# A change to a kernel

A Trainium2 kernel in raw Bass. Each change is traced through the code before it is run; then its result is given, and at the end why.

## The inputs

From the reference program:

~~~python
D_MODEL = 1024
BATCH = 1
SEQ = 256
DEPTH = 2
N_MIXERS = 2
N_ATTN_LAYERS = (DEPTH + 1) // 2
N_HGRN_LAYERS = DEPTH // 2
ATT_HEADS = 16
ATT_HEAD_DIM = 64
ATT_KV_HEADS = 2
Q_LORA_RANK = 256
IDX_HEADS = 8
IDX_DIM = 128
INDEX_TOPK = 256
Q_BLOCK = 128
ATT_KV_DIM = ATT_KV_HEADS * ATT_HEAD_DIM
ATT_IN_DIM = Q_LORA_RANK + 2 * ATT_KV_DIM + IDX_DIM + IDX_HEADS
HGRN_EXPAND = 128
HGRN_HEADS = D_MODEL // HGRN_EXPAND
HGRN_F_DIM = HGRN_HEADS * HGRN_EXPAND
HGRN_V_DIM = D_MODEL // HGRN_HEADS
HGRN_CHUNK = 64
HGRN_IN_DIM = 2 * HGRN_F_DIM + D_MODEL + D_MODEL
D_FF = -(-8 * D_MODEL // (3 * 256)) * 256
ROPE_THETA = 500000.0
ATT_ROT_DIM = ATT_HEAD_DIM // 4
IDX_ROT_DIM = IDX_DIM // 4
DEEPNORM_ALPHA = (2 * DEPTH) ** 0.25
DEEPNORM_BETA = (8 * DEPTH) ** -0.25
LN_EPS = 1e-5
RMS_EPS = 1e-6
DEPTH_2 = 1
CHUNK = 64
GLA_HEADS = 4
GLA_DK = 128
GLA_DV = 256
GLA_LOWRANK = 16
GLA_GATE_TEMP = 16.0
MLA_HEADS = 8
MLA_Q_LORA = 384
MLA_KV_LORA = 256
MLA_NOPE = 128
def setup_inputs(seed=0):
    out = dict(first_inputs(seed))
    for name, value in second_inputs(seed + 1).items():
        if name != "x":
            out[name + "_2"] = value
    return out
def setup_inputs(seed=0):
    import zlib
    import numpy as np
    out = dict(_drawn_inputs(seed))
    spreads = {}
    factors = {'att_g_cq': 7.5,
     'att_g_ik': 7.673,
     'att_b_ik': 8.0,
     'hgrn_g_norm': 7.647,
     'gla_norm_2': 27.536,
     'q_norm_2': 8.0,
     'kv_norm_2': 8.0,
     'b_gate_2': 8.0,
     'post_mix_norm_2': 3.307,
     'pre_ffn_norm_2': 3.423,
     'post_ffn_norm_2': 17.106,
     'b_a2_2': 3.976}
    for name, (base, spread) in spreads.items():
        noise = np.random.default_rng([zlib.crc32(name.encode()), seed]).standard_normal(out[name].shape)
        drawn = base * np.exp(spread * noise) if base else spread * noise
        out[name] = __import__('jax').numpy.asarray(drawn.astype(out[name].dtype))
    for name, factor in factors.items():
        out[name] = (out[name] * factor).astype(out[name].dtype)
    return out
~~~

## The kernel

This version passes the check below. Parts that the changes do not touch are left out, as marked.

~~~python
import math
import numpy as np
import concourse.bass as bass
from concourse import mybir
from contextlib import ExitStack
F32 = mybir.dt.float32
F32R = mybir.dt.float32r
BF16 = mybir.dt.bfloat16
I32 = mybir.dt.int32
ALU = mybir.AluOpType
ACT = mybir.ActivationFunctionType
AX = mybir.AxisListType
# ... lines 13 to 32 left out
NOT_CAUSAL, TAKEN = -3.0e38, -3.3e38
# ... lines 34 to 39 left out
SCRATCH, LINE = 8192, 512
TW = 2048
ROW = TW + 128
class Signal:
    def __init__(self, sem):
        self.sem, self.n, self.read = sem, 0, {}
    def up(self, k=1):
        self.n += k
        return k
    def now(self):
        return self.n
    def due(self, engine, k=1):
        self.read[id(engine)] = self.read.get(id(engine), 0) + k
        return self.read[id(engine)]
    def seen(self, engine):
        return self.read.get(id(engine), 0)
    def skip(self, engine, k):
        self.read[id(engine)] = self.read.get(id(engine), 0) + k
# ... lines 58 to 138 left out
def build(nc, A, out, marks):
    ctx = ExitStack()
    at = [SCRATCH + 128]
    with ctx:
        def sb(name, shape, dt=F32):
            at[0] = -(-(at[0] + math.prod(shape[1:]) * (2 if dt == BF16 else 4)) // 32) * 32
# ... lines 145 to 147 left out
        def until_line(offset):
            gap = (offset - at[0]) % LINE
            if gap:
                sb("gap%d" % at[0], [P, gap // 4])
# ... lines 152 to 176 left out
        small = sb("small", [P, 128])
# ... lines 178 to 191 left out
        def cut(at, *shape):
            n = math.prod(shape)
            assert at + n <= ARENA
            ap = arena[:, at:at + n]
# ... lines 196 to 201 left out
            return ap
        NREST = GLR + QL2 + KVL2 + MR
        above = 2 * NF * T
        r = cut(above, KD, T)
        silu_g, hp = cut(above, 2, 2, 256), cut(above + 1024, 2, 2, 256)
        gain = [cut(above + 2048 + i * D, D) for i in range(4)]
        hs = cut(2 * D, 2, D)
        q, iq = cut(0, 2, D), cut(2048, 2, D)
        qt, iqt = cut(4096, KD, T), cut(6144, KD, T)
        kr = cut(8192, 2, 256)
        kd = cut(8704, 2, KVH, 2, HD)
        kpad = cut(9216, KVH, 2, T)
        cq, cqt = cut(10240, 2, 256), cut(10752, 2, T)
        relus = cut(11264, IH, P), cut(0, IH, T)
        x_raw = cut(0, KD, T)
        dw = cut(13984, 2 * IH, P)
        score = cut(12800, 3 * P)
        top8 = cut(13184, 2, 8)
        wi = cut(13200, 2, IH)
        lg = [cut(at, 2, 3 * P) for at in (13216, 13984, 12288)]
        pts = cut(14752, 2, 2, 3 * P)
        kit, kis = cut(16288, T), cut(16544, 2, P)
        tmp = cut(16800, 4, 256)
        causal = cut(17824, P)
        pos_i, pos_t = small[:, 126:128].bitcast(I32), trig_t[:, 0, :].bitcast(I32)
        ang24 = cut(12544, 2, 48)
        row_i, col_i, xor_i = (cut(13312 + j * CH, CH).bitcast(I32) for j in range(3))
        row_f, col_f, apart, far, ge = (*(cut(13504 + j * CH, CH) for j in range(4)), cut(13760, 6, CH))
        hv, hgate = cut(0, 2, D), cut(2048, 4, 2, T)
        LEV = 2 * 2 * T
        lev = cut(4096, 8 * LEV + T)
        hq, sig = cut(12544, 3, 2 * T), cut(14080, 2, 2 * T)
        masked_a = cut(15360, 2, len(MASKED) * CH)
        at_h = cut(16256, 2, 3, P)
        o_sq = cut(17024, 4, P)
        evens = [cut(15104, T), cut(17536, P)]
        lb, one_lb, lb_x = small[:, 84:92], small[:, 92:100], small[:, 100:124]
        gates, sg, gv = cut(0, 16, T), cut(4096, KD, T), cut(6144, 2, D)
        gq, gk, gb = cut(8192, GH, T), cut(9216, GH, T), cut(10240, GH, T)
        kdec, tk = cut(11264, GH, T), cut(12288, 2, NREST)
        gqh = cut(13728, 3, GH, T)
        z, nz = cut(11264, GH * T), cut(13728, GH * T)
        at_g = cut(16800, 2, 3 * P)
        ha, fl = sbias[0:GLR, 0:T], sbias[:, T:T + 24].rearrange("p (h f) -> p h f", h=GH)
        g_sq, g_rs, g_tmp = cut(9216, 2, 512), cut(10240, 2, T), cut(10752, 512)
        kx, krot = cut(17568, 2, 2, P), cut(17568, 2, T)
        qn, kn, vm, rr = cut(6144, KD, T), cut(8192, KD, T), cut(10240, 2, D), cut(13728, 4, T)
        rs = cut(14752, 2, 2, T)
        lgm = [cut(14752 + 768 * i, 2, 3 * P) for i in range(3)]
        kp = cut(4096, 2, T)
        ptm, otm = cut(17568, 2, 2, 3 * P), cut(12288, 2, 2, T)
        ps = ctx.enter_context(nc.psum_tensor("ps", [P, 8, 512], F32))
        x_in, pos_in, c_in, stored = sem("x_in"), sem("pos_in"), sem("c_in"), sem("stored")
        late_in = sem("late_in")
        xt_in = sem("xt_in")
        stage_in = [sem(f"stage_in{s}") for s in range(RING)]
        hi_done, lo_done, used = sem("hi_done"), sem("lo_done"), sem("used")
        act_step, dve_step, pool_step = Signal(sem("act_step")), Signal(sem("dve_step")), Signal(sem("pool_step"))
        def signals(names):
            return [Signal(sem(n)) for n in names.split()]
        consts, reduced, xt_ps, xt_done, xh_done, x_ready, nh_done, nx_ready = signals(
            "consts reduced xt_ps xt_done xh_done x_ready nh_done nx_ready")
        gains_in = sem("gains_in")
        y0_ps, y1_ps, var_ready, rs_ready, xn_ready, x2_ready, h2_ready = signals(
            "y0_ps y1_ps var_ready rs_ready xn_ready x2_ready h2_ready")
        gu_ps, tp_ps, hh_done, v0_ps = signals("gu_ps tp_ps hh_done v0_ps")
        numbers, trig_done, reduced_t, trig_t_done = signals("numbers trig_done reduced_t trig_t_done")
        first_hi, first_lo = signals("first_hi first_lo")
        QUARTER = TW // 4
        cqh_done, sq_done, ss_ps, rs_cq, iq_ps, iq_done, q_ps, q1_rot, q1_done, kr_done, kis_ready, k_rot = signals(
            "cqh_done sq_done ss_ps rs_cq iq_ps iq_done q_ps q1_rot q1_done kr_done kis_ready k_rot")
        kd_ps, kpad_done, score_ps, scored, dw_ready = signals("kd_ps kpad_done score_ps scored dw_ready")
        ki_var, ki_rstd, cq_ready, kd_ready, kt_ps, kt_ready = signals(
            "ki_var ki_rstd cq_ready kd_ready kt_ps kt_ready")
        iq_rot, iqt_ps, iqt_done, ix_ps, relu_done, q_copied, taken, best = signals(
            "iq_rot iqt_ps iqt_done ix_ps relu_done q_copied taken best")
        q_rot, qt_ps, qt_done, sel_done = signals("q_rot qt_ps qt_done sel_done")
        lg_ps, lg_free, nmx_ready, p_ready, pn_ready, pt_ps, pts_done, ot_ps, oh_done = signals(
            "lg_ps lg_free nmx_ready p_ready pn_ready pt_ps pts_done ot_ps oh_done")
        s_done, h_mul, h_ready = signals("s_done h_mul h_ready")
        lb_in, lb_exp, hg_v, f_sig, x_sig, x_done, squared, hg_rs, normed = signals(
            "lb_in lb_exp hg_v f_sig x_sig x_done squared hg_rs normed")
        based, grown, carried, levels_ps, cross_ready, masked_ready, at_summed, at_ready, av_ps = signals(
            "based grown carried levels_ps cross_ready masked_ready at_summed at_ready av_ps")
        b2_d, b2_a, ha_ps, ha_done, z_ps, z_done, nz_done, sp_done, gb_done, kdec_e, gqh_done, gates_done = signals(
            "b2_d b2_a ha_ps ha_done z_ps z_done nz_done sp_done gb_done kdec_e gqh_done gates_done")
        ga_ps, ga_at, go_ps, go_sq, go_mean, go_rs, ya_done, g_normed = signals(
            "ga_ps ga_at go_ps go_sq go_mean go_rs ya_done g_normed")
        lat_scaled, kx_done, lat_ps, lat_hi, lat_lo, krot_done, kp_done, kn_ps, m_a, m_d = signals(
            "lat_scaled kx_done lat_ps lat_hi lat_lo krot_done kp_done kn_ps m_a m_d")
        ml_ps, ml_read, mx_done, mp_done, mt_ps, mt_done, mo_ps, mo_done, mf_ps, oh_up, ol_up = signals(
            "ml_ps ml_read mx_done mp_done mt_ps mt_done mo_ps mo_done mf_ps oh_up ol_up")
        FIRST = dict(marks)
        t_wo, t_ffn0, t_hi, t_hx, t_hwo, t_ffn1 = (FIRST[k] for k in ("wo", "ffn0", "hi", "hx", "hwo", "ffn1"))
        t_rest, t_gv, t_gq, t_gk, t_gg, t_gate, t_uq, t_ukv, t_gwo, t_mwo, t_out, t_ffn2 = (FIRST[k] for k in (
            "rest", "gv", "gq", "gk", "gg", "gate", "uq", "ukv", "gwo", "mwo", "out", "ffn2"))
        stationary = {0, *(t_hx + i for i, (x, j) in enumerate(HX) if x != "g"), *range(t_gq, t_ukv), *range(t_gwo, t_out),
                      *(base + f for base in (t_ffn0, t_ffn1, t_ffn2) for f in range(2 * BY_TOKEN, NF))}
        moving = {1, 3, *(t_hx + i for i, (x, j) in enumerate(HX) if x == "g"), *range(t_rest, t_gq)}
        SHIFT = [16 if n in stationary else 48 if n in moving else 0 for n in range(FIRST["end"])]
        tiles = range(FIRST["end"])
        KQ = QL2 // P
        HR = MR // 2
        come = [16 * (n // RING + 1) for n in tiles]
        def load(sp, n):
            if n >= RING:
                sp.wait_ge(used, n - RING + 1)
            if n == 1:
                sp.dma_start(tile_of(stage, 1, 0, KD * IW), A["tiles"][1, :, 0:KD * IW]).then_inc(stage_in[1], 16)
                return
            sp.dma_start(tile_of(stage, n), A["tiles"][n]).then_inc(stage_in[ring(n)], 16)
        def ring(n):
            return n % RING
        def hi(act, n):
            act.wait_ge(stage_in[ring(n)], come[n])
            part = (0, KD * IW if n == 1 else TW)
            nc.scalar.activation(tile_of(wh, n, *part), tile_of(stage, n, *part), ACT.Copy).then_inc(hi_done, 1)
        def lo(pool, n):
            pool.wait_ge(hi_done, n + 1)
            nc.gpsimd.tensor_tensor(tile_of(wl, n), tile_of(stage, n), tile_of(wh, n).bitcast(F32), ALU.subtract
            ).then_inc(lo_done, 1)
        his = [1]
        def hi_until(act, n):
            while his[0] <= min(n, len(tiles) - 1):
                hi(act, his[0])
                his[0] += 1
        V = nc.vector
        mm = nc.tensor.matmul
        def mm3(out_, lhs, rhs, start, stop, skip=False):
            (lh, ll), (rh, rl) = lhs, rhs
            mm(out_, lh, rh, start=start, stop=False, skip_group_check=skip)
            mm(out_, lh, rl, start=False, stop=False, skip_group_check=skip)
            return mm(out_, ll, rh, start=False, stop=stop, skip_group_check=skip)
        def low_ready(pe, n):
            if n == 1:
                pe.wait_ge(first_lo.sem, 5)
            else:
                pe.wait_ge(lo_done, n - 1)
        def tile_a(pe, n, b, kt=KD, width=256, m_cols=(0, 128), x0=0, done=True, fresh=None, src=None, only=None):
            low_ready(pe, n)
            high, low = src or (xh, xl)
            for m, c in enumerate(m_cols):
                if only not in (None, m):
                    continue
                for k in range(kt):
                    o = k * width + c
                    if fresh and m == 0 and k % 2 == 0:
                        pe.wait_ge(fresh.sem, fresh.due(pe))
                    last = mm3(ps[:, b + m // 2, m % 2 * T:(m % 2 + 1) * T],
                               (tile_of(wh, n, o, o + P), tile_of(wl, n, o, o + P)), (high[:, x0 + k, :], low[:, x0 + k, :]),
                               k == 0, k == kt - 1)
            if done:
                last.then_inc(used, 1)
            return last
        def tile_b(pe, n, outs, kt=KD, width=256, cols=256, done=True, fresh=None):
            low_ready(pe, n)
# ... lines 358 to 368 left out
        def rows_t(pe, n, t, bank, k_hi, k_lo, start, stop, src=None, halves=(0, 1)):
# ... lines 370 to 372 left out
            for c in halves:
                for k in range(2):
                    o = k * D + c * 512
                    last = mm3(ps[:, bank + c, :], (high[:, k_hi + k, x], low[:, k_lo + k, x]),
                               (tile_of(wh, n, o, o + 512), tile_of(wl, n, o, o + 512)), start and k == 0, stop and k == 1, skip=True)
            return last
        def setup_pool(pool):
# ... lines 380 to 393 left out
            nc.gpsimd.memset(causal, 3.4e38).then_inc(pool_step.sem, pool_step.up())
# ... lines 395 to 421 left out
        def reduce_angles(dve, x, n, y, width):
            for c in range(2):
                cols = slice(c * width, (c + 1) * width)
                last = V.tensor_scalar(n[:, cols], x[:, cols], 1 / (2 * math.pi), 0.0 if c else 0.25, ALU.mult, ALU.add)
            step(dve, last)
            step(dve, V.tensor_scalar(n, n, MAGIC, MAGIC, ALU.add, ALU.subtract))
            for part in TURN:
                step(dve, V.scalar_tensor_tensor(out=y if part is TURN[-1] else x, in0=n, scalar=-part, in1=x,
                                                 op0=ALU.mult, op1=ALU.add))
            step(dve, V.tensor_scalar(y[:, 0:width], y[:, 0:width], math.pi / 2, None, ALU.add))
# ... lines 432 to 456 left out
        def setup_dve2(dve):
# ... lines 458 to 474 left out
            for x in (apart, row_f):
                V.tensor_scalar(far, x, float(CH), float(-CH), ALU.is_ge, ALU.mult).then_inc(dve_step.sem, dve_step.up())
                dve.wait_ge(dve_step.sem, dve_step.now())
                V.tensor_tensor(x, x, far, ALU.add).then_inc(dve_step.sem, dve_step.up())
# ... lines 479 to 493 left out
            V.tensor_tensor(top, lb_x[:, 0:8], lb_x[:, 8:16], ALU.add).then_inc(dve_step.sem, dve_step.up())
# ... lines 495 to 501 left out
            V.tensor_tensor(lb, lb_x[:, 0:8], lb_x[:, 8:16], ALU.add).then_inc(dve_step.sem, dve_step.up())
# ... lines 503 to 505 left out
            V.tensor_scalar(one_lb, lb, -1.0, 1.0, ALU.mult, ALU.add).then_inc(dve_step.sem, dve_step.up())
# ... lines 507 to 530 left out
        def rope(engine, step, done, scratch, x, cs, heads, half):
# ... lines 532 to 540 left out
            engine.tensor_tensor(up, m[2], m[3], ALU.add).then_inc(done.sem, done.up())
            engine.wait_ge(done.sem, done.now())
        def rope_ps(dve, done, x, cos, sin, half, to, m_ps, m_sb, scale=None):
            lo_, up = x[..., 0:half], x[..., half:2 * half]
            def times(out_, y, c):
                if scale is None:
                    return V.tensor_tensor(out_, y, c, ALU.mult)
                return V.scalar_tensor_tensor(out=out_, in0=y, scalar=scale, in1=c, op0=ALU.mult, op1=ALU.mult)
# ... lines 549 to 553 left out
            V.tensor_tensor(to[..., half:2 * half], m_ps[1], m_sb[1], ALU.add).then_inc(done.sem, done.up())
# ... lines 555 to 632 left out
                if h % 4 == 0:
                    pe.wait_ge(iqt_done.sem, iqt_done.due(pe))
                last = mm(ps[:, late[h // 2], h % 2 * T:(h % 2 + 1) * T], iqt[:, h, P:T], kit, start=True, stop=True)
                if h % 2:
                    last.then_inc(ix_ps.sem, ix_ps.up())
            index_turn(0)
            weigh(1, 0, T)
            pe.wait_ge(iqt_done.sem, iqt_done.due(pe, 2))
            for h in range(IH):
                last = mm(ps[:, 4 + h // 4, h % 4 * P:(h % 4 + 1) * P], iqt[:, h, 0:P], kit[:, 0:P], start=True, stop=True)
                if h % 4 == 3:
                    last.then_inc(ix_ps.sem, ix_ps.up())
            low_ready(pe, 3)
            keys_part(0, range(0, 4))
            weigh(0, 1, P)
            keys_part(0, range(4, KD))
            keys_part(1, range(KD)).then_inc(used, 1)
            pe.wait_ge(scored.sem, 2)
            query(4, 0, (1, 3)).then_inc(q_ps.sem, q_ps.up())
            query(4, 1, (6, 7)).then_inc(used, 1)
            pe.wait_ge(kd_ready.sem, kd_ready.due(pe, 2 * KVH))
            for gr in range(KVH):
                for t in range(2):
                    last = nc.tensor.transpose(ps[:, 2, gr * T + t * P:gr * T + (t + 1) * P],
                                               kd[:, t, gr, :, :].rearrange("p a b -> p (a b)"), ident[:])
            last.then_inc(kd_ps.sem, kd_ps.up())
            pe.wait_ge(q_rot.sem, q_rot.due(pe))
            for t in range(2):
                if t:
                    pe.wait_ge(q1_done.sem, q1_done.due(pe))
                for h in range(KD):
                    last = nc.tensor.transpose(ps[:, Q_BANK[h // 2], h % 2 * T + t * P:h % 2 * T + (t + 1) * P],
                                               q[:, t, h * P:(h + 1) * P], ident[:])
                    if t and h % 2:
                        last.then_inc(qt_ps.sem, qt_ps.up())
            def logits(i):
                if i == 0:
                    pe.wait_ge(kpad_done.sem, kpad_done.due(pe))
                    pe.wait_ge(sel_done.sem, 1)
                if i < 3:
                    pe.wait_ge(qt_done.sem, (1, 2, 4)[i])
                for e in range(2):
                    h = 2 * i + e
                    gr = h // (HEADS // KVH)
                    b = 2 * (i % 2) + e
                    mm(ps[:, b, 0:P], qt[:, i, 0:P], kpad[:, gr, e, 0:P], start=True, stop=True)
                    last = mm(ps[:, b, P:3 * P], qt[:, i, P:T], kpad[:, gr, e, :], start=True, stop=True)
                return last
            def weighted(i, e, pt, last_of_pair):
                gr = (2 * i + e) // (HEADS // KVH)
                o = ps[e * HD:(e + 1) * HD, 6 + i % 2, :]
                val = [kr[:, t, P + gr * HD:P + (gr + 1) * HD] for t in range(2)]
                mm(o[:, 0:P], val[0], pt[:, 0:P], start=True, stop=True)
                mm(o[:, P:T], val[0], pt[:, P:2 * P], start=True, stop=False)
                return mm(o[:, P:T], val[1], pt[:, 2 * P:3 * P], start=False, stop=True)
            attend_pe(pe, HEADS // 2, logits, weighted, 11)
            pe.wait_ge(x_ready.sem, x_ready.due(pe, 2))
            for j in range(4):
                last = rows_t(pe, t_wo + j, 0, 4, 2 * j, 2 * j, j == 0, j == 3)
            last.then_inc(y0_ps.sem, y0_ps.up())
            for j in range(4):
                rows_t(pe, t_wo + j, 1, 6, 2 * j, 2 * j, j == 0, j == 3).then_inc(used, 1)
                if j == 2:
                    flip_pe(pe, 0, 4, x_res)
        def attend_pe(pe, pairs, logits, weighted, warm=0):
            def value(i):
                pe.wait_ge(pts_done.sem, pts_done.due(pe))
                if i >= 2:
                    pe.wait_ge(x_ready.sem, x_ready.due(pe))
                for e in range(2):
                    last = weighted(i, e, pts[:, i % 2, e, :], e)
                last.then_inc(ot_ps.sem, ot_ps.up())
            for i in range(2):
                logits(i).then_inc(lg_ps.sem, lg_ps.up())
            keep_warm(7, warm)
            for i in range(pairs):
                if i + 2 < pairs:
                    pe.wait_ge(lg_free.sem, lg_free.due(pe))
                    logits(i + 2).then_inc(lg_ps.sem, lg_ps.up())
                pe.wait_ge(pn_ready.sem, pn_ready.due(pe))
                if i >= 1:
                    pe.wait_ge(pts_done.sem, pts_done.seen(pe) + 1)
                for e in range(2):
                    for c in range(3):
                        last = nc.tensor.transpose(ps[:, 4 + e, c * P:(c + 1) * P],
                                                   lg[i % 3][:, e, c * P:(c + 1) * P], ident[:])
                last.then_inc(pt_ps.sem, pt_ps.up())
                if i >= 1:
                    value(i - 1)
            value(pairs - 1)
            lg_free.skip(pe, 2)
        def attend_act(act, pairs, scale, outputs):
            def exps(i):
                act.wait_ge(nmx_ready.sem, nmx_ready.due(act))
                for e in range(2):
                    for t, (c0, c1) in enumerate(((0, P), (P, 3 * P))):
                        at = 8 + 8 * (i % 2) + 2 * e + t
                        x = lg[i % 3][:, e, c0:c1]
                        ins = nc.scalar.activation(x, x, ACT.Exp, bias=small[:, at + 4:at + 5], scale=scale,
                                                   accum_out=small[:, 16 + at:17 + at])
                ins.then_inc(p_ready.sem, p_ready.up())
            exps(0)
            exps(1)
            for i in range(pairs):
                act.wait_ge(pt_ps.sem, pt_ps.due(act))
                nc.scalar.activation(pts[:, i % 2, :, :], ps[:, 4:6, 0:3 * P], ACT.Copy
                ).then_inc(pts_done.sem, pts_done.up())
                if i >= 1:
                    act.wait_ge(ot_ps.sem, ot_ps.due(act))
                    outputs(i - 1)
                if i + 2 < pairs:
                    exps(i + 2)
            act.wait_ge(ot_ps.sem, ot_ps.due(act))
            outputs(pairs - 1)
        def attend_dve(dve, pairs, scale, bias, outputs):
            def masked(i):
                dve.wait_ge(lg_ps.sem, lg_ps.due(dve))
                x = lg[i % 3]
                if i >= 3:
                    dve.wait_ge(pt_ps.sem, pt_ps.seen(dve) + i - 2)
# ... lines 753 to 760 stand in the diff
                dve.wait_ge(dve_step.sem, dve_step.now())
                V.tensor_scalar(small[:, at + 4:at + 8], small[:, at:at + 4], -scale, None, ALU.mult
                ).then_inc(nmx_ready.sem, nmx_ready.up())
            def normalised(i):
                dve.wait_ge(p_ready.sem, p_ready.due(dve))
                at = 24 + 8 * (i % 2)
                V.reciprocal(small[:, at + 4:at + 8], small[:, at:at + 4]).then_inc(dve_step.sem, dve_step.up())
                dve.wait_ge(dve_step.sem, dve_step.now())
                for e in range(2):
                    for t, (c0, c1) in enumerate(((0, P), (P, 3 * P))):
                        x = lg[i % 3][:, e, c0:c1]
                        w = at + 4 + 2 * e + t
                        ins = V.tensor_scalar(x, x, small[:, w:w + 1], None, ALU.mult)
                ins.then_inc(pn_ready.sem, pn_ready.up())
            masked(0)
            masked(1)
            normalised(0)
            for i in range(pairs):
                if i + 2 < pairs:
                    masked(i + 2)
                if i + 1 < pairs:
                    normalised(i + 1)
                if i >= 1:
                    dve.wait_ge(oh_done.sem, oh_done.due(dve))
                    outputs(i - 1)
            pt_ps.skip(dve, pairs)
            dve.wait_ge(oh_done.sem, oh_done.due(dve))
            outputs(pairs - 1)
        def dsa_act(act):
            act.wait_ge(consts.sem, consts.due(act, 2))
            act.wait_ge(used, 1)
            act.wait_ge(c_in, 16)
            for k in range(2):
                last = nc.scalar.activation(hh[:, 20 + k, :], ps[:, CQ_BANK[k], 0:T], ACT.Copy, scale=gt[:, 44 + k:45 + k])
            last.then_inc(cqh_done.sem, cqh_done.up())
            hi_until(act, 3)
            late_loads(act)
            act.wait_ge(cq_ready.sem, cq_ready.due(act))
            for k in range(2):
                last = nc.scalar.activation(cqt[:, k, :], ps[:, CQ_BANK[k], 0:T], ACT.Square)
            last.then_inc(sq_done.sem, sq_done.up())
            setup_act2(act)
            nc.scalar.preload_act_table_set("natural_log_exp_and_others")
            act.wait_ge(ki_var.sem, ki_var.due(act))
            nc.scalar.activation(small[:, 66:70:2], small[:, 61:65:2], ACT.Ln, bias=eps[:, 0:1]
            ).then_inc(act_step.sem, act_step.up())
            act.wait_ge(act_step.sem, act_step.now())
            nc.scalar.activation(small[:, 70:74:2], small[:, 66:70:2], ACT.Exp, scale=-0.5
            ).then_inc(ki_rstd.sem, ki_rstd.up())
            act.wait_ge(ss_ps.sem, ss_ps.due(act))
            nc.scalar.activation(small[:, 2:4], ps[:, 3, 0:2], ACT.Ln, scale=0.5, bias=eps[:, 1:2]
            ).then_inc(act_step.sem, act_step.up())
            act.wait_ge(act_step.sem, act_step.now())
            nc.scalar.activation(small[:, 4:6], small[:, 2:4], ACT.Exp, scale=-0.5).then_inc(rs_cq.sem, rs_cq.up())
            act.wait_ge(rs_cq.sem, rs_cq.now())
            hi_until(act, 5)
            def index_plain(t):
                act.wait_ge(iq_rot.sem, iq_rot.due(act))
                nc.scalar.activation(iq[:, t, :].rearrange("p (h f) -> p h f", h=IH)[:, :, 2 * IROT:],
                                     heads_of(4 + 2 * t, P)[:, :, 2 * IROT:], ACT.Copy, scale=small[:, 4 + t:5 + t]
                ).then_inc(iq_done.sem, iq_done.up())
            def index_turned(t):
                for b in range(2):
                    act.wait_ge(iqt_ps.sem, iqt_ps.due(act))
                    nc.scalar.activation(iqt[:, 4 * b:4 * b + 4, t * P:(t + 1) * P], bank4(4 + 2 * t + b), ACT.Copy
                    ).then_inc(iqt_done.sem, iqt_done.up())
            index_plain(1)
            index_turned(1)
            for c, b in enumerate((1, 3, 6, 7)):
                act.wait_ge(ix_ps.sem, ix_ps.due(act))
                nc.scalar.activation(two(relus[1], c), bank2(b), ACT.Relu).then_inc(relu_done.sem, relu_done.up())
                if c == 0:
                    index_plain(0)
            index_turned(0)
            hi_until(act, 6)
            for b in range(2):
                act.wait_ge(ix_ps.sem, ix_ps.due(act))
                nc.scalar.activation(relus[0][:, 4 * b:4 * b + 4, :], bank4(4 + b), ACT.Relu
                ).then_inc(relu_done.sem, relu_done.up())
            hi_until(act, 7)
# ... lines 841 to 849 left out
            for c in range(2):
                last = nc.scalar.activation(q[:, 0, c * 512:(c + 1) * 512], ps[:, 1 + 2 * c, :], ACT.Copy,
                                            scale=small[:, 4:5])
# ... lines 853 to 859 left out
            nc.scalar.activation(q[:, 1, :].rearrange("p (h f) -> p h f", h=HEADS)[:, :, 2 * ROT:],
                                 heads_of(6, HD)[:, :, 2 * ROT:], ACT.Copy, scale=small[:, 5:6]
# ... lines 862 to 866 left out
            def outputs(i):
                nc.scalar.activation(xh[:, i, :], ps[:, 6 + i % 2, 0:T], ACT.Copy
                ).then_inc(oh_done.sem, oh_done.up())
            attend_act(act, HEADS // 2, HD ** -0.5, outputs)
        def dsa_dve(dve):
# ... lines 872 to 878 left out
            for t in range(2):
                last = V.bn_stats(small[:, 40 + 6 * t:46 + 6 * t], ki[:, t, :])
            step(dve, last)
            for t in range(2):
                last = V.bn_aggr(small[:, 60 + 2 * t:62 + 2 * t], small[:, 40 + 6 * t:46 + 6 * t])
# ... lines 884 to 886 left out
            for t in range(2):
                last = V.tensor_scalar(ki[:, t, :], ki[:, t, :], small[:, 60 + 2 * t:61 + 2 * t],
                                       small[:, 70 + 2 * t:71 + 2 * t], ALU.subtract, ALU.mult)
            step(dve, last)
            step(dve, V.tensor_tensor(ki, ki, kg[:, 0:1, :].to_broadcast([P, 2, P]), ALU.mult))
            step(dve, V.tensor_tensor(ki, ki, kg[:, 1:2, :].to_broadcast([P, 2, P]), ALU.add))
# ... lines 893 to 900 left out
            def index_rope(t):
# ... lines 902 to 904 left out
                rope_ps(dve, iq_rot, heads_of(4 + 2 * t, P), c_, s_, IROT,
                        iq[:, t, :].rearrange("p (h f) -> p h f", h=IH), m0, m1, small[:, 4 + t:5 + t])
# ... lines 907 to 959 left out
            rope_ps(dve, q1_rot, heads_of(6, HD), c_, s_, ROT,
                    q[:, 1, :].rearrange("p (h f) -> p h f", h=HEADS), m0, m1, small[:, 5:6])
# ... lines 962 to 966 left out
        def dsa_pool(pool):
# ... lines 968 to 979 left out
            gp.tensor_tensor(up, m[2], m[3], ALU.add).then_inc(k_rot.sem, k_rot.up())
# ... lines 981 to 1022 left out
        def root_act(act, t, which):
            act.wait_ge(var_ready.sem, var_ready.due(act))
            nc.scalar.activation(log_of(t), var_of(t), ACT.Ln, bias=eps[:, which:which + 1]
            ).then_inc(act_step.sem, act_step.up())
            act.wait_ge(act_step.sem, act_step.now())
            nc.scalar.activation(root_of(t), log_of(t), ACT.Exp, scale=-0.5).then_inc(rs_ready.sem, rs_ready.up())
        def layer_norm_dve(dve, t, bank, g, b_, gains, done):
            y = ps[:, bank:bank + 2, :]
            V.scalar_tensor_tensor(out=y, in0=wide(x_res[:, t, :]), scalar=ALPHA, in1=y, op0=ALU.mult, op1=ALU.add
# ... lines 1032 to 1041 left out
            for b in range(2):
                c = slice(b * 512, (b + 1) * 512)
                V.scalar_tensor_tensor(out=x_res[:, t, c], in0=ps[:, bank + b, :], scalar=root_of(t),
                                       in1=gain[b_][:, c], op0=ALU.mult, op1=ALU.add).then_inc(done.sem, done.up())
        def rms_add_dve(dve, t, bank, g, gains, done):
# ... lines 1047 to 1049 left out
            V.scalar_tensor_tensor(out=var_of(t), in0=mean_of(t), scalar=mean_of(t), in1=var_of(t),
                                   op0=ALU.mult, op1=ALU.add).then_inc(var_ready.sem, var_ready.up())
# ... lines 1052 to 1056 left out
            for b in range(2):
                x = x_res[:, t, b * 512:(b + 1) * 512]
                V.scalar_tensor_tensor(out=x, in0=ps[:, bank + b, :], scalar=root_of(t), in1=x,
                                       op0=ALU.mult, op1=ALU.add).then_inc(done.sem, done.up())
        def pre_act(act, t, bank):
            act.wait_ge(x2_ready.sem, x2_ready.due(act, 2))
            y, x = ps[:, bank:bank + 2, :], wide(x_res[:, t, :])
            nc.scalar.activation(y, x, ACT.Square, accum_out=stat[:, 32 + t:33 + t]).then_inc(act_step.sem, act_step.up())
            act.wait_ge(act_step.sem, act_step.now())
            nc.scalar.activation(stat[:, 34 + t:35 + t], stat[:, 32 + t:33 + t], ACT.Ln, scale=1.0 / D, bias=eps[:, 1:2]
            ).then_inc(act_step.sem, act_step.up())
            act.wait_ge(act_step.sem, act_step.now())
            nc.scalar.activation(stat[:, 36 + t:37 + t], stat[:, 34 + t:35 + t], ACT.Exp, scale=-0.5
            ).then_inc(act_step.sem, act_step.up())
            act.wait_ge(act_step.sem, act_step.now())
            for b in range(2):
                nc.scalar.activation(ps[:, bank + b, :], x_res[:, t, b * 512:(b + 1) * 512], ACT.Copy,
                                     scale=stat[:, 36 + t:37 + t]).then_inc(h2_ready.sem, h2_ready.up())
# ... lines 1075 to 1090 left out
        def ffn_pe(pe, base, G, TP, flip, src=None, after=None):
            mul, ready = h_mul.seen(pe), h_ready.seen(pe)
            def product(n, t, part=range(4)):
# ... lines 1094 to 1096 left out
                for k in part:
                    o = k * 512
                    last = mm3(ps[:, pair_bank(G, p, t), :], (xh[:, 4 * h + k, x], xl[:, 4 * h + k, x]),
                               (tile_of(wh, n, o, o + 512), tile_of(wl, n, o, o + 512)), h + k == 0, h == 1 and k == 3, skip=True)
# ... lines 1101 to 1166 left out
            h_mul.skip(pe, 2 * PAIRS)
            h_ready.skip(pe, PAIRS)
        def ffn_act(act, base, TP, G):
# ... lines 1170 to 1201 left out
            h_mul.skip(act, 2 * PAIRS)
        def ffn_dve(dve, base, TP, G):
# ... lines 1204 to 1231 left out
            tp_ps.skip(dve, BY_TOKEN)
# ... lines 1233 to 1365 left out
        def total(l):
            at = 2 * T - (2 * T >> (l - 1)) if l else 0
            return ps[:, 3 if l else 0, at:at + (2 * T >> l)]
        def hgrn_act(act):
# ... lines 1370 to 1372 left out
            def sigmoid(n, source, to, done):
# ... lines 1374 to 1376 left out
                nc.scalar.activation(to, source, ACT.Exp, scale=-1.0).then_inc(act_step.sem, act_step.up())
                act.wait_ge(act_step.sem, act_step.now())
                nc.scalar.activation(to, to, ACT.Ln, bias=1.0).then_inc(act_step.sem, act_step.up())
                act.wait_ge(act_step.sem, act_step.now())
                nc.scalar.activation(to, to, ACT.Exp, scale=-1.0).then_inc(done.sem, done.up())
            def f_gate(j):
                sigmoid(t_hx + HX.index(("f", j)), ps[:, 0, :], ps[:, 0, :], act_step)
                act.wait_ge(act_step.sem, act_step.now())
                for e in range(2):
                    x = ps[:, 0, e * T:(e + 1) * T]
                    h = 2 * j + e
                    ins = nc.scalar.activation(x, x, ACT.Identity, bias=lb[:, h:h + 1], scale=one_lb[:, h:h + 1])
# ... lines 1389 to 1410 left out
            def squares(h):
                act.wait_ge(av_ps.sem, h + 1)
                for t in range(2):
                    at = h % 4 * 2 + t
                    ins = nc.scalar.activation(o_sq[:, h % 2 * 2 + t, :], ps[:, 6, h % 2 * T + t * P:h % 2 * T + (t + 1) * P],
                                               ACT.Square, accum_out=small[:, at:at + 1])
                ins.then_inc(squared.sem, squared.up())
            def roots(j):
                act.wait_ge(squared.sem, 2 * j + 2)
                at = j % 2 * 4
                nc.scalar.activation(small[:, 8 + at:12 + at], small[:, at:at + 4], ACT.Ln, scale=1.0 / P, bias=eps[:, 1:2]
                ).then_inc(act_step.sem, act_step.up())
                act.wait_ge(act_step.sem, act_step.now())
                nc.scalar.activation(small[:, 16 + at:20 + at], small[:, 8 + at:12 + at], ACT.Exp, scale=-0.5
                ).then_inc(hg_rs.sem, hg_rs.up())
            def uppers(j):
                act.wait_ge(xt_ps.sem, xt_ps.due(act))
                nc.scalar.activation(two(xh, j), bank2(TURNED[j]), ACT.Copy, scale=gt[:, 43:44]
# ... lines 1429 to 1471 left out
        def hgrn_dve(dve):
# ... lines 1473 to 1491 left out
            def growth(j):
                dve.wait_ge(levels_ps.sem, 2 * j)
                dve.wait_ge(x_done.sem, HX_X.index(("q", j)) + 1)
                V.tensor_scalar(lev[:, 2 * T:4 * T], ps[:, 0, :], -1.0, 1.0, ALU.mult, ALU.add)
# ... lines 1496 to 1511 left out
            def place(h):
                dve.wait_ge(masked_ready.sem, h + 1)
                step(dve, V.tensor_reduce(at_c(), masked_a.rearrange("p i (l t) -> p i t l", t=CH), AX.X, ALU.add))
                V.tensor_copy(at_h[0:CH, h % 2, 0:2, 0:CH], at_c()[0:CH, :, :])
                V.tensor_copy(at_h[CH:P, h % 2, 0:2, CH:P], at_c()[CH:P, :, :]).then_inc(at_ready.sem, at_ready.up())
            def summed(h):
                dve.wait_ge(masked_ready.sem, h + 1)
                dve.wait_ge(at_ready.sem, h)
                V.tensor_reduce(at_c(), masked_a.rearrange("p i (l t) -> p i t l", t=CH), AX.X, ALU.add
                ).then_inc(at_summed.sem, at_summed.up())
                dve.wait_ge(at_summed.sem, at_summed.now())
            def norm(j):
                dve.wait_ge(hg_rs.sem, j + 1)
                dve.wait_ge(x_done.sem, HX_X.index(("g", j)) + 1)
                for e in range(2):
                    for t in range(2):
                        x = hgate[:, j, t, e * P:(e + 1) * P]
                        at = 16 + j % 2 * 4 + 2 * e + t
                        ins = V.scalar_tensor_tensor(out=x, in0=ps[:, 6, e * T + t * P:e * T + (t + 1) * P],
                                                     scalar=small[:, at:at + 1], in1=x, op0=ALU.mult, op1=ALU.mult)
# ... lines 1532 to 1682 left out
        def latents(act):
            for i, (c0, c1) in enumerate(((GLR, GLR + QL2), (GLR + QL2, GLR + QL2 + KVL2))):
                for t in range(2):
                    nc.scalar.activation(flat(gates)[:, 0:c1 - c0], tk[:, t, c0:c1], ACT.Square,
                                         accum_out=small[:, 2 * i + t:2 * i + t + 1]
                    ).then_inc(act_step.sem, act_step.up())
                    act.wait_ge(act_step.sem, act_step.now())
                nc.scalar.activation(small[:, 4 + 2 * i:6 + 2 * i], small[:, 2 * i:2 * i + 2], ACT.Ln,
                                     scale=1.0 / (c1 - c0), bias=eps[:, 1:2]).then_inc(act_step.sem, act_step.up())
                act.wait_ge(act_step.sem, act_step.now())
                nc.scalar.activation(small[:, 4 + 2 * i:6 + 2 * i], small[:, 4 + 2 * i:6 + 2 * i], ACT.Exp, scale=-0.5
                ).then_inc(act_step.sem, act_step.up())
                act.wait_ge(act_step.sem, act_step.now())
                for t in range(2):
                    ins = nc.scalar.activation(tk[:, t, c0:c1], tk[:, t, c0:c1], ACT.Copy,
                                               scale=small[:, 4 + 2 * i + t:5 + 2 * i + t])
            ins.then_inc(lat_scaled.sem, lat_scaled.up())
        def gla_act(act):
            for o in range(GATES_AT):
                n = t_rest + o
                hi_until(act, n + 4)
                if o == 5:
                    act.wait_ge(z_ps.sem, z_ps.due(act))
                    act.wait_ge(b2_d.sem, 3)
                    for h in range(GH):
                        ins = nc.scalar.activation(z[:, h * T:(h + 1) * T],
                                                   ps[:, 5 + h // 2, h % 2 * T:(h % 2 + 1) * T],
                                                   ACT.Identity, bias=gt[:, 32 + h:33 + h])
# ... lines 1711 to 1717 left out
                if j < 2:
                    nc.scalar.activation(gq[:, 2 * j:2 * j + 2, :], b, ACT.Copy, scale=GK ** -0.5
# ... lines 1720 to 1724 left out
                if o == 7:
                    act.wait_ge(nz_done.sem, nz_done.due(act))
                    nc.scalar.activation(nz, nz, ACT.Exp).then_inc(act_step.sem, act_step.up())
                    act.wait_ge(act_step.sem, act_step.now())
                    nc.scalar.activation(nz, nz, ACT.Ln, bias=1.0).then_inc(sp_done.sem, sp_done.up())
                if o == 8:
                    act.wait_ge(lat_ps.sem, lat_ps.due(act))
                    for m in range(5):
                        ins = nc.scalar.activation(lat_h[:, m, :], ps[:, 4 + m // 2, m % 2 * T:(m % 2 + 1) * T], ACT.Copy,
                                                   scale=gt[:, 38 + m:39 + m])
                    ins.then_inc(lat_hi.sem, lat_hi.up())
                if o == 10:
                    act.wait_ge(gb_done.sem, gb_done.due(act))
                    nc.scalar.activation(flat(fl), flat(fl), ACT.Exp)
                    nc.scalar.activation(flat(kdec), flat(kdec), ACT.Exp).then_inc(kdec_e.sem, kdec_e.up())
                    nc.scalar.preload_act_table(ACT.Silu)
            nc.scalar.preload_act_table_set("natural_log_exp_and_others")
            def gate(j):
                hi_until(act, t_gate + j + 4)
                act.wait_ge(used, t_gate + j + 1)
                for k in range(2):
                    m = 2 * j + k
                    ins = nc.scalar.activation(gates[:, m, :], bank2(j % 3)[:, k, :], ACT.Exp, scale=-1.0,
                                               bias=gt[:, m:m + 1])
                ins.then_inc(b2_a.sem, b2_a.up())
            def sigmoid(c):
                act.wait_ge(b2_a.sem, GATES_AT + 2 * c + 2 - B2_D)
                x = flat(gates[:, 4 * c:4 * c + 4, :])
                nc.scalar.activation(x, x, ACT.Ln, bias=1.0).then_inc(act_step.sem, act_step.up())
                act.wait_ge(act_step.sem, act_step.now())
                nc.scalar.activation(x, x, ACT.Exp, scale=-1.0).then_inc(gates_done.sem, gates_done.up())
# ... lines 1756 to 1759 left out
            def roots(h):
                act.wait_ge(go_mean.sem, go_mean.due(act))
                nc.scalar.activation(g_rs[:, h % 2, :], ps[:, 3, 0:T], ACT.Ln, scale=0.5, bias=eps[:, 1:2]
                ).then_inc(act_step.sem, act_step.up())
                act.wait_ge(act_step.sem, act_step.now())
                nc.scalar.activation(g_rs[:, h % 2, :], g_rs[:, h % 2, :], ACT.Exp, scale=-0.5
# ... lines 1766 to 1784 left out
        def turned(dve, done, to, x1, x2, cos, sin):
# ... lines 1786 to 1791 left out
            V.tensor_tensor(out2, x2, out2, ALU.add).then_inc(done.sem, done.up())
        def gla_dve(dve):
# ... lines 1794 to 1829 left out
            for h in range(GH):
                V.tensor_tensor_scan(gb[:, h, :], restart[:], z[:, h * T:(h + 1) * T], 0.0, ALU.mult, ALU.add
# ... lines 1832 to 1835 left out
            V.tensor_tensor(fl[:, :, 3:5], ends[:, :, 1:3], ends[:, :, 2:4], ALU.add
            ).then_inc(dve_step.sem, dve_step.up())
            dve.wait_ge(dve_step.sem, dve_step.now())
            V.tensor_tensor(fl[:, :, 5:6], fl[:, :, 3:4], ends[:, :, 3:4], ALU.add
# ... lines 1840 to 1847 left out
            for c0 in range(3):
                V.tensor_copy(gqh[:, c0, :, c0 * CH:(c0 + 1) * CH], gq[:, :, c0 * CH:(c0 + 1) * CH]
                ).then_inc(dve_step.sem, dve_step.up())
                for c in range(c0 + 1, NCH):
                    f = {(0, 1): 0, (1, 2): 1, (2, 3): 2, (0, 2): 3, (1, 3): 4, (0, 3): 5}[c0, c]
                    V.tensor_tensor(gqh[:, c0, :, c * CH:(c + 1) * CH], gq[:, :, c * CH:(c + 1) * CH],
# ... lines 1854 to 1876 left out
        def mla_pe(pe):
# ... lines 1878 to 1899 left out
            def logits(i):
# ... lines 1901 to 1907 left out
                for e in range(2):
                    h = 2 * i + e
                    for t, (c0, c1) in enumerate(((0, P), (P, 3 * P))):
                        y = slice(t * P, (t + 1) * P)
                        mm(ps[:, e, c0:c1], qn[:, h, y], kn[:, h, 0:c1 - c0], start=True, stop=False)
                        last = mm(ps[:, e, c0:c1], rr[:, i, y], kp[:, e, 0:c1 - c0], start=False, stop=True)
# ... lines 1914 to 1993 left out
        def mla_act(act):
# ... lines 1995 to 2008 left out
            def exps(i):
                at = 8 + 12 * i
                act.wait_ge(mx_done.sem, i + 1)
                nc.scalar.activation(small[:, at + 4:at + 8], small[:, at:at + 4], ACT.Copy, scale=-(MN + MR) ** -0.5
                ).then_inc(act_step.sem, act_step.up())
                act.wait_ge(act_step.sem, act_step.now())
                for e in range(2):
                    for t, (c0, c1) in enumerate(((0, P), (P, 3 * P))):
                        k = at + 4 + 2 * e + t
                        x = lgm[i % 3][:, e, c0:c1]
                        ins = nc.scalar.activation(x, x, ACT.Exp, bias=small[:, k:k + 1], scale=(MN + MR) ** -0.5,
                                                   accum_out=small[:, k + 4:k + 5])
# ... lines 2021 to 2052 left out
        def mla_dve(dve):
# ... lines 2054 to 2060 left out
            for h in range(MH):
                j, a = h // 4, slice(h % 4 * HR, (h % 4 + 1) * HR)
                for x, (y, op) in enumerate(((x1, ALU.subtract), (x2, ALU.add))):
# ... lines 2064 to 2078 left out
            def masked(i):
# ... lines 2080 to 2083 left out
                V.tensor_tensor(x, ps[:, 0:2, 0:3 * P], mbias[:].unsqueeze(1).to_broadcast([P, 2, 3 * P]), ALU.add
                ).then_inc(ml_read.sem, ml_read.up())
                dve.wait_ge(ml_read.sem, ml_read.now())
                at = 8 + 12 * i
                mx = small[:, at:at + 4].rearrange("p (e t) -> p e t", e=2)
                V.tensor_reduce(mx[:, :, 0], x[:, :, 0:P], AX.X, ALU.max)
                V.tensor_reduce(mx[:, :, 1], x[:, :, P:3 * P], AX.X, ALU.max).then_inc(mx_done.sem, mx_done.up())
            def normalised(i):
                dve.wait_ge(mp_done.sem, i + 1)
                at = 16 + 12 * i
                step(dve, V.reciprocal(small[:, at:at + 4], small[:, at:at + 4]))
                dve.wait_ge(mo_ps.sem, i + 1)
                for e in range(2):
                    for t in range(2):
                        k = 16 + 12 * i + 2 * e + t
                        ins = V.tensor_scalar(otm[:, i % 2, t, e * P:(e + 1) * P], ps[:, 6, t * T + e * P:t * T + (e + 1) * P],
                                              small[:, k:k + 1], None, ALU.mult)
# ... lines 2101 to 2126 left out
            for c in range(5):
                if c < 4:
# ... lines 2129 to 2132 left out
                    V.tensor_tensor(bank2(4 + c), bank2(4 + c), two(gates, c), ALU.add
# ... lines 2134 to 2146 left out
        def finish_dve(dve):
# ... lines 2148 to 2160 left out
            V.scalar_tensor_tensor(out=var_of(1), in0=mean_of(1), scalar=mean_of(1), in1=var_of(1),
                                   op0=ALU.mult, op1=ALU.add).then_inc(var_ready.sem, var_ready.up())
# ... lines 2163 to 2165 left out
            for b in range(2):
                x = x_res[:, 1, b * 512:(b + 1) * 512]
                V.scalar_tensor_tensor(out=x, in0=ps[:, 4 + b, :], scalar=root_of(1), in1=x,
                                       op0=ALU.mult, op1=ALU.add).then_inc(x2_ready.sem, x2_ready.up())
# ... lines 2170 to 2187 left out
        def _(act):
# ... lines 2189 to 2198 left out
            nc.scalar.activation(lb_x[:, 0:16], lb_x[:, 0:16], ACT.Exp).then_inc(lb_exp.sem, lb_exp.up())
# ... lines 2200 to 2216 left out
        def _(pool):
# ... lines 2218 to 2225 left out
            pool.wait_ge(pn_ready.sem, HEADS // 2)
# ... lines 2227 to 2284 left out
~~~

## The check

Each version is built for the chip and then run in the instruction-level simulator with its race detector on. The run must end, and the outputs must be finite and agree with the reference within bounds. A version can fail by a data race, a semaphore race, a deadlock, NaN or inf, wrong values, a read of memory that it has not written, or a refusal by the build. The simulator fills memory that was never written with NaN and refuses most reads of bytes that still belong to an earlier tile.

## Change 1, to the kernel above

~~~diff
--- before.py
+++ after.py
@@ -753,8 +753,7 @@
                 at = 8 + 8 * (i % 2)
                 for e in range(2):
                     for t, (c0, c1) in enumerate(((0, P), (P, 3 * P))):
-                        ins = V.tensor_tensor_reduce(x[:, e, c0:c1], ps[:, 2 * (i % 2) + e, c0:c1], bias[:, c0:c1], 1.0, -3.0e38,
-                                                     ALU.add, ALU.max, small[:, at + 2 * e + t:at + 2 * e + t + 1])
+                        ins = V.scalar_tensor_tensor(out=x[:, e, c0:c1], in0=ps[:, 2 * (i % 2) + e, c0:c1], scalar=1.0, in1=bias[:, c0:c1], op0=ALU.mult, op1=ALU.add, accum_out=small[:, at + 2 * e + t:at + 2 * e + t + 1])
                 ins.then_inc(lg_free.sem, lg_free.up())
                 dve.wait_ge(lg_free.sem, lg_free.now())
                 V.tensor_copy(small[:, at:at+1], small[:, at:at+1]).then_inc(dve_step.sem, dve_step.up())
~~~

### Trace

1. The diff has one hunk, in `masked(i)` of `attend_dve`. `V.tensor_tensor_reduce(x[:, e, c0:c1], ps[...], bias[:, c0:c1], 1.0, -3.0e38, ALU.add, ALU.max, small[...])` becomes `V.scalar_tensor_tensor(out=..., in0=ps[...], scalar=1.0, in1=bias[...], op0=ALU.mult, op1=ALU.add, accum_out=small[...])`. It touches `lg[i % 3]`, PSUM banks `2*(i%2)+e`, the bias rows and `small` columns `at..at+3`. The semaphores `lg_free`, `dve_step` and `nmx_ready` keep their lines.

2. Is the elementwise result the same? Old: logit + bias. New: (logit * 1.0) + bias. These give the same value in the same fp32 tile, with the same slices: (0,128) and (128,384), widths 128 and 256. That part closes.

3. Are the operands legal? There is one PSUM tensor input (`ps`) and one SBUF tensor input (`bias`), within the limit of one PSUM tensor input stated in the Trainium skill's PSUM page. The output is fp32 in SBUF, and the accumulator column is [P,1] in SBUF. The kernel already uses `scalar_tensor_tensor` with a PSUM `in0` and an SBUF `in1`, in `layer_norm_dve` and `norm`. None of the printed uses has `accum_out` on this instruction, so the printed lines do not prove that the builder takes it. No printed rule refuses it.

4. Does ordering change? For i=0, at=8, columns 8..11 are written by four instructions; the last increments `lg_free` and `dve.wait_ge(lg_free.sem, lg_free.now())` follows. The small `tensor_copy` on column `at` then increments `dve_step`, which is waited on before the multiply by `-scale`. For i=1, at=16, columns 16..19. For i=2 the set returns to at=8 and bank 0/1; for i=7, at=16 and banks 2/3. The banks, columns and increments are those of the old line. `logits(i + 2)` still waits on `lg_free` before overwriting the banks. No new race or deadlock arises here.

5. What lands in the accumulator column? The old call named a reduction operator, `ALU.max`, with seed -3.0e38, so the column held the row maximum. The new call names only `ALU.mult` and `ALU.add`, both elementwise; max appears nowhere. Whether the accumulator folds with a plain sum or with `op1`, the operator is add. The column therefore holds the sum of logit + bias over the block. The Trainium skill does not say which default this instruction's accumulator uses, but no argument asks for max.

6. Who reads it? `V.tensor_scalar(small[:, at + 4:at + 8], small[:, at:at + 4], -scale, None, ALU.mult)` makes the bias for `activation(x, x, ACT.Exp, bias=small[:, at + 4:at + 5], scale=scale, accum_out=...)`. The exponent is scale*(x - column), with scale = 64**-0.5 = 0.125. With a maximum this is at most 0. With a sum it has no such bound.

7. Trace a causal row. For t=0, query 0 keeps one key, and 127 of the 128 entries carry the mask. The exact mask value is in left-out lines, but it must be large and negative, -B, for the softmax to drop the keys. The sum is about -127B. For a kept key, the exponent is about 0.125*127B, roughly 15.9B. Even B = 1000 gives about 15,900, far past the fp32 exp limit near 88.7, so exp gives +inf. If B is near 3e38 (`NOT_CAUSAL` is -3.0e38), the sum itself overflows to -inf and the negated bias is +inf, which again gives exp = +inf.

8. Could the mask be applied without a large bias? `attend_dve` adds only `bias[:, c0:c1]`, and `exps` applies no further mask, so the negative entries must be in `bias`. The suspicion stands.

9. Follow it on. `accum_out=small[:, 16 + at:17 + at]` sums to +inf. `V.reciprocal` gives 0. `V.tensor_scalar(x, x, small[:, w:w + 1], None, ALU.mult)` computes inf * 0 = NaN. The transposes and the value matmuls carry this into `xh` and from there into the residual for those tokens. Query 0 exists in all 8 pairs, so the fault is met in pair 0 on every schedule.

10. Weighing: synchronisation, banks and operand placement are unchanged. The lost max reduction makes the softmax shift a sum, and masked rows overflow deterministically. Merely wrong finite values would need a mask too small to mask. A build refusal over `accum_out` remains a lesser possibility. The forecast is inf and then NaN in the first attention layer.

Verdict before the run: it produces NaN or inf (chance of passing: 4 in 100).

### Result

The version produced NaN or inf.

~~~text
NonfiniteError: small has 126 nonfinite elements, 98.4375%
~~~

## Trying a fix

Steps 5 and 7 found this. The 126 nonfinite elements, 98.4375% of 128, fit one [P, 1] sum column of `small`: causal rows 0 to 125 hold two or more masks, likely -3.0e38, and overflow. Rows 126 and 127 do not. A maximum is needed.

~~~diff
--- before.py
+++ after.py
@@ -754,8 +754,10 @@
                 for e in range(2):
                     for t, (c0, c1) in enumerate(((0, P), (P, 3 * P))):
-                        ins = V.scalar_tensor_tensor(out=x[:, e, c0:c1], in0=ps[:, 2 * (i % 2) + e, c0:c1], scalar=1.0, in1=bias[:, c0:c1], op0=ALU.mult, op1=ALU.add, accum_out=small[:, at + 2 * e + t:at + 2 * e + t + 1])
+                        ins = V.scalar_tensor_tensor(out=x[:, e, c0:c1], in0=ps[:, 2 * (i % 2) + e, c0:c1], scalar=1.0, in1=bias[:, c0:c1], op0=ALU.mult, op1=ALU.add)
                 ins.then_inc(lg_free.sem, lg_free.up())
                 dve.wait_ge(lg_free.sem, lg_free.now())
-                V.tensor_copy(small[:, at:at+1], small[:, at:at+1]).then_inc(dve_step.sem, dve_step.up())
+                mx = small[:, at:at + 4].rearrange("p (e t) -> p e t", e=2)
+                V.tensor_reduce(mx[:, :, 0], x[:, :, 0:P], AX.X, ALU.max)
+                V.tensor_reduce(mx[:, :, 1], x[:, :, P:3 * P], AX.X, ALU.max).then_inc(dve_step.sem, dve_step.up())
                 dve.wait_ge(dve_step.sem, dve_step.now())
                 V.tensor_scalar(small[:, at + 4:at + 8], small[:, at:at + 4], -scale, None, ALU.mult
~~~

Two `tensor_reduce` calls with `ALU.max` run after the `lg_free` wait and fill all four columns, as `masked` in `mla_dve` does. The last one takes over the single `dve_step` increment of the copy, so every count stands, and `nmx_ready` still follows both reads of `x`. The shift is again the row maximum and the exponent is at most 0. The small remaining risk is a race report on the first reduction, which carries no increment of its own. Chance of passing: 93 in 100.

The patched version passed the check.

The run confirms that the row maximum, restored by two `tensor_reduce` calls, clears the message; the patched version was not run on a chip. The patch cures the fault and keeps `scalar_tensor_tensor`. It gives up the `accum_out` half of the change, so the maximum takes a read of `x` of its own, and it drops the self-copy of column `at`. The mask value in the cause, marked likely, rests on left-out lines. The race report that the forecast allowed for did not come.

## Why change 1 failed

The rule comes from the code: the softmax shift must be at least about as large as the greatest biased logit of its row, which a sum over masked entries is not. Before the change, `ALU.max` with the seed `-3.0e38` named that reduction inside the same instruction.

A chip would likely be harmed too: the Trainium skill's VectorE page gives FP32 internal compute, where this sum overflows. No chip run was made.

The trace in hindsight. Step 5 decided it: "The new call names only `ALU.mult` and `ALU.add`", so the maximum is lost.

Step 7's second case, "the sum itself overflows to -inf", is the one the result supports. Its first case, a finite sum with overflow only in exp, would leave the accumulated column finite. The count of rows points to that column, ahead of the inf and NaN chain of step 9, which the run does not show.

Steps 7 and 8 inferred the mask from left-out lines; the count fits a mask above half of the fp32 maximum. It also fits an accumulator that adds, in the simulator, which step 5 had left open between two forms of add. The doubt of steps 3 and 10 about a refusal over `accum_out` is closed: the version ran. The patched version passed with the maximum restored and the elementwise part of the change kept, which bears out step 2.

To carry over. When a fused reduce with a named operator is replaced by an instruction with `accum_out`, check which operator fills the accumulator. If it adds, the column is not the maximum, even where the sum stays finite. Then sum the mask constants of one row in fp32: two entries of -3.0e38 already overflow.
